# A change to a kernel

A Trainium2 kernel in Tile. Each change is traced through the code before it is run; then its result is given, and at the end why.

## The reference

~~~python
import jax, jax.numpy as jnp
from jax import lax
import numpy as np
D_MODEL = 1024
BATCH = 1
SEQ = 1024
DEPTH = 1
CHUNK = 64
N_META = 16
Q_BLOCK = 128
EPS = 1e-6
ROPE_THETA = 10000.0
CONV_W = 256
CONV_K = 3
MLA_HEADS = 8
QK_NOPE = 64
QK_ROPE = 32
QK_HEAD = QK_NOPE + QK_ROPE
V_HEAD = 64
MLA_W = MLA_HEADS * V_HEAD
Q_RANK = 256
KV_RANK = 128
RET_HEADS = 4
RET_HEAD = 64
RET_W = RET_HEADS * RET_HEAD
D_MIX = CONV_W + MLA_W + RET_W
IN_SPLITS = (CONV_W, CONV_W, CONV_W, CONV_W, Q_RANK, KV_RANK, QK_ROPE, MLA_W, RET_W, RET_W, RET_W, RET_W)
D_IN = int(np.sum(IN_SPLITS))
IN_OFFSETS = tuple(int(o) for o in np.cumsum(IN_SPLITS)[:-1])
kernel_name = "hybrid_conv_mla_retention_trunk"
def rms_norm(x, w):
    xf = x.astype(jnp.float32)
    y = xf * lax.rsqrt(jnp.mean(xf * xf, axis=-1, keepdims=True) + EPS)
    return (y * w.astype(jnp.float32)).astype(x.dtype)
def rope_tables(n_pos, dim, dtype):
    inv = 1.0 / (ROPE_THETA ** (jnp.arange(0, dim, 2, dtype=jnp.float32) / dim))
    ang = jnp.arange(n_pos, dtype=jnp.float32)[:, None] * inv[None, :]
    return jnp.cos(ang).astype(dtype), jnp.sin(ang).astype(dtype)
def apply_rope(x, cos, sin):
    x1, x2 = jnp.split(x, 2, axis=-1)
    c = cos[:, None, :]
    s = sin[:, None, :]
    return jnp.concatenate([x1 * c - x2 * s, x1 * s + x2 * c], axis=-1)
def chunk_ids(n):
    pos = jnp.arange(n)
    return jnp.where(pos < N_META, 0, 1 + (pos - N_META) // CHUNK)
def short_conv_mixer(xin, b, c, z, conv_w, conv_b):
    L = xin.shape[1]
    u = jnp.pad(c * xin, ((0, 0), (CONV_K - 1, 0), (0, 0)))
    y = conv_b
    for j in range(CONV_K):
        y = y + u[:, j:j + L] * conv_w[j]
    return b * y * jax.nn.silu(z)
def mla_mixer(c_q, c_kv, k_rope, z, q_a_norm, w_uq, kv_a_norm, w_ukv, q_norm, k_norm, cos, sin):
    B, L, _ = c_q.shape
    q = (rms_norm(c_q, q_a_norm) @ w_uq).reshape(B, L, MLA_HEADS, QK_HEAD)
    kv = (rms_norm(c_kv, kv_a_norm) @ w_ukv).reshape(B, L, MLA_HEADS, QK_NOPE + V_HEAD)
    k_nope, v = kv[..., :QK_NOPE], kv[..., QK_NOPE:]
    k_r = jnp.broadcast_to(k_rope[:, :, None, :], (B, L, MLA_HEADS, QK_ROPE))
    k = jnp.concatenate([k_nope, k_r], axis=-1)
    q = rms_norm(q, q_norm)
    k = rms_norm(k, k_norm)
    q = jnp.concatenate([q[..., :QK_NOPE], apply_rope(q[..., QK_NOPE:], cos, sin)], axis=-1)
    k = jnp.concatenate([k[..., :QK_NOPE], apply_rope(k[..., QK_NOPE:], cos, sin)], axis=-1)
    Lp = -(-L // Q_BLOCK) * Q_BLOCK
    pad = ((0, 0), (0, Lp - L), (0, 0), (0, 0))
    q = jnp.pad(q, pad)
    k = jnp.pad(k, pad)
    v = jnp.pad(v, pad)
    cid = chunk_ids(Lp)
    n_blk = Lp // Q_BLOCK
    q_blocks = q.reshape(B, n_blk, Q_BLOCK, MLA_HEADS, QK_HEAD).transpose(1, 0, 2, 3, 4)
    cid_blocks = cid.reshape(n_blk, Q_BLOCK)
    scale = QK_HEAD ** -0.5
    neg = jnp.finfo(jnp.float32).min
    def attend(args):
        qb, qc = args
        s = jnp.einsum('bqhd,bkhd->bhqk', qb, k).astype(jnp.float32) * scale
        mask = cid[None, :] <= qc[:, None]
        s = jnp.where(mask[None, None], s, neg)
        p = jax.nn.softmax(s, axis=-1).astype(v.dtype)
        return jnp.einsum('bhqk,bkhd->bqhd', p, v)
    o = lax.map(attend, (q_blocks, cid_blocks))
    o = o.transpose(1, 0, 2, 3, 4).reshape(B, Lp, MLA_W)[:, :L]
    return o * jax.nn.silu(z)
def retention_mixer(q, k, v, z, ret_norm, cos, sin):
    B, L, _ = q.shape
    dt = q.dtype
    q = apply_rope(q.reshape(B, L, RET_HEADS, RET_HEAD), cos, sin)
    k = apply_rope(k.reshape(B, L, RET_HEADS, RET_HEAD), cos, sin) * (RET_HEAD ** -0.5)
    v = v.reshape(B, L, RET_HEADS, RET_HEAD)
    front = CHUNK - N_META
    back = (-(front + L)) % CHUNK
    pad = ((0, 0), (front, back), (0, 0), (0, 0))
    n_chk = (front + L + back) // CHUNK
    qc = jnp.pad(q, pad).reshape(B, n_chk, CHUNK, RET_HEADS, RET_HEAD)
    kc = jnp.pad(k, pad).reshape(B, n_chk, CHUNK, RET_HEADS, RET_HEAD)
    vc = jnp.pad(v, pad).reshape(B, n_chk, CHUNK, RET_HEADS, RET_HEAD)
    log_g = jnp.log1p(-jnp.exp2(-5.0 - jnp.arange(RET_HEADS, dtype=jnp.float32)))
    idx = jnp.arange(CHUNK, dtype=jnp.float32)
    intra_decay = jnp.exp(log_g[:, None, None] * jnp.abs(idx[:, None] - idx[None, :])).astype(dt)
    kv_decay = jnp.exp(log_g[:, None] * (CHUNK - 1.0 - idx)[None, :]).astype(dt)
    q_decay = jnp.exp(log_g[:, None] * (idx + 1.0)[None, :]).astype(dt)
    chunk_decay = jnp.exp(log_g * CHUNK).astype(dt)
    s = jnp.einsum('bnchd,bnmhd->bnhcm', qc, kc) * intra_decay
    o_intra = jnp.einsum('bnhcm,bnmhd->bnchd', s, vc)
    kv = jnp.einsum('bnmhd,hm,bnmhe->nbhde', kc, kv_decay, vc)
    def step(state, kv_n):
        return state * chunk_decay[None, :, None, None] + kv_n, state
    _, prev = lax.scan(step, jnp.zeros_like(kv[0]), kv)
    o_cross = jnp.einsum('bnchd,nbhde->bnche', qc, prev) * q_decay.T[None, None, :, :, None]
    o = (o_intra + o_cross).reshape(B, n_chk * CHUNK, RET_HEADS, RET_HEAD)[:, front:front + L]
    o = rms_norm(o, ret_norm).reshape(B, L, RET_W)
    return o * jax.nn.silu(z)
def setup_inputs(seed: int = 0) -> dict:
    key = jax.random.key(seed)
    ks = jax.random.split(key, 16)
    f32 = jnp.float32
    def nrm(k, shape, scale):
        return jax.random.normal(k, shape, f32) * scale
    def gain(k, shape):
        return 1.0 + 0.05 * jax.random.normal(k, shape, f32)
    return {
        "x": jax.random.normal(ks[0], (BATCH, SEQ, D_MODEL), f32),
        "meta_tokens": nrm(ks[1], (N_META, D_MODEL), 1.0),
        "ln_w": gain(ks[2], (DEPTH, D_MODEL)),
        "w_in": nrm(ks[3], (DEPTH, D_MODEL, D_IN), D_MODEL ** -0.5),
        "w_out": nrm(ks[4], (DEPTH, D_MIX, D_MODEL), D_MIX ** -0.5),
        "conv_w": nrm(ks[5], (DEPTH, CONV_K, CONV_W), CONV_K ** -0.5),
        "conv_b": nrm(ks[6], (DEPTH, CONV_W), 0.02),
        "q_a_norm": gain(ks[7], (DEPTH, Q_RANK)),
        "w_uq": nrm(ks[8], (DEPTH, Q_RANK, MLA_HEADS * QK_HEAD), Q_RANK ** -0.5),
        "kv_a_norm": gain(ks[9], (DEPTH, KV_RANK)),
        "w_ukv": nrm(ks[10], (DEPTH, KV_RANK, MLA_HEADS * (QK_NOPE + V_HEAD)), KV_RANK ** -0.5),
        "q_norm": gain(ks[11], (DEPTH, QK_HEAD)),
        "k_norm": gain(ks[12], (DEPTH, QK_HEAD)),
        "ret_norm": gain(ks[13], (DEPTH, RET_HEAD)),
    }
def reference(x, meta_tokens, ln_w, w_in, w_out, conv_w, conv_b, q_a_norm, w_uq, kv_a_norm, w_ukv,
              q_norm, k_norm, ret_norm):
    B = x.shape[0]
    meta = jnp.broadcast_to(meta_tokens[None].astype(x.dtype), (B, N_META, D_MODEL))
    h = jnp.concatenate([meta, x], axis=1)
    L = h.shape[1]
    cos_m, sin_m = rope_tables(L, QK_ROPE, h.dtype)
    cos_r, sin_r = rope_tables(L, RET_HEAD, h.dtype)
    for l in range(DEPTH):
        u = rms_norm(h, ln_w[l])
        (cx, cb, cc, cz, cq, ckv, krope, mz, rq, rk, rv, rz) = jnp.split(u @ w_in[l], IN_OFFSETS, axis=-1)
        y_conv = short_conv_mixer(cx, cb, cc, cz, conv_w[l], conv_b[l])
        y_mla = mla_mixer(cq, ckv, krope, mz, q_a_norm[l], w_uq[l], kv_a_norm[l], w_ukv[l],
                          q_norm[l], k_norm[l], cos_m, sin_m)
        y_ret = retention_mixer(rq, rk, rv, rz, ret_norm[l], cos_r, sin_r)
        y = jnp.concatenate([y_conv, y_mla, y_ret], axis=-1)
        h = h + y @ w_out[l]
    return h[:, N_META:]
_drawn_inputs = setup_inputs
def setup_inputs(seed=0):
    import zlib
    import numpy as np
    out = dict(_drawn_inputs(seed))
    spreads = {}
    factors = {'conv_b': 33.472,
     'q_a_norm': 8.0,
     'kv_a_norm': 8.0,
     'q_norm': 8.0,
     'k_norm': 8.0,
     'ret_norm': 13.873}
    for name, (base, spread) in spreads.items():
        noise = np.random.default_rng([zlib.crc32(name.encode()), seed]).standard_normal(out[name].shape)
        drawn = base * np.exp(spread * noise) if base else spread * noise
        out[name] = __import__('jax').numpy.asarray(drawn.astype(out[name].dtype))
    for name, factor in factors.items():
        out[name] = (out[name] * factor).astype(out[name].dtype)
    return out
~~~

## The kernel

This version passes the check below. Parts that the changes do not touch are left out, as marked.

~~~python
import math
import concourse.bass as bass
import concourse.tile as tile
from concourse import mybir
from concourse.masks import make_identity
F32 = mybir.dt.float32
F32R = mybir.dt.float32r
BF16 = mybir.dt.bfloat16
AF = mybir.ActivationFunctionType
ALU = mybir.AluOpType
AX = mybir.AxisListType
P = 128
D = 1024
KT = D // P
NM = 16
SEQ = 1024
NT = SEQ // P
L = NM + SEQ
H = 8
EPS = 1e-6
BIG = 2.0 ** 100
UNITS = ["mz", "A", "r0", "r1", "c0", "c1"]
UCOLS = {"mz": 512, "A": 416, "r0": 512, "r1": 512, "c0": 512, "c1": 512}
UOFF = {}
# ... lines 25 to 28 left out
WTOT = _o
V_LN, V_QA, V_KVA, V_QN, V_KN, V_CW, V_CB, V_RN = 0, 8, 10, 11, 12, 13, 19, 21
NV = 22
C_TA = 0
C_TB = C_TA + 9 * 32
C_RA = C_TB + 9 * 32
C_RB = C_RA + 9 * 64
C_DT = C_RB + 9 * 64
C_EQ = C_DT + 4 * P
C_KD = C_EQ + 4
C_KM = C_KD + 4
C_G = C_KM + 4
NC_ = C_G + 2
def trunk(tc, ins, outs):
    from contextlib import ExitStack
    nc = tc.nc
    PSUM = bass.MemoryType.PSUM
# ... lines 46 to 48 left out
    def pool(name, bufs=1, **kw):
        st = ExitStack()
        p = st.enter_context(tc.tile_pool(name=name, bufs=bufs, reuse_waits="tile", **kw))
        return p, st.close
    top = ExitStack()
    NA, NW, GA = 4, 11, 0
    cp = top.enter_context(tc.tile_pool(name="cp", bufs=1))
    wp = top.enter_context(tc.tile_pool(name="wp", bufs=12))
    wsp = top.enter_context(tc.tile_pool(name="wsp", bufs=3))
    hp_pool = top.enter_context(tc.tile_pool(name="hpp", bufs=2))
    dp = top.enter_context(tc.tile_pool(name="dp", bufs=1, space=bass.MemoryType.DRAM))
    vxe = cp.tile([P, 3, 9], F32, name="vxe")
    q_s = dp.tile([NT, P, 768], F32, name="q_s")
    k_s = dp.tile([NT, P, 768], F32, name="k_s")
    v_s = dp.tile([L, 512], F32, name="v_s")
    mz_s = dp.tile([4, P, SEQ], F32, name="mz_s")
    y_s = dp.tile([4, P, SEQ], F32, name="y_s")
    p_s = dp.tile([2, SEQ, 512], F32, name="p_s")
    vec = cp.tile([P, NV], F32, name="vec")
    wrow = cp.tile([P, 128], F32, name="wrow")
    ident = cp.tile([P, P], F32, name="ident")
    make_identity(nc, ident)
    acts = cp.tile([P, 1], F32, name="acts")
    half_neg = cp.tile([P, 16], F32, name="half_neg")
    nc.gpsimd.memset(half_neg, -0.5)
    ones = cp.tile([P, P], F32, name="ones")
    nc.gpsimd.memset(ones, 1.0)
    vx = cp.tile([P, 9], F32, name="vx")
    r = cp.tile([P, 9], F32, name="r")
    kmh = cp.tile([96, H, NM], F32R, name="kmh")
    kml = cp.tile([96, H, NM], F32R, name="kml")
    wqk = cp.tile([P, 1], F32, name="wqk")
    def rsqrt(out, in_, n, rows=P):
        nc.gpsimd.tensor_tensor(out, in_, half_neg[:rows, :n], op=ALU.pow)
    def split(hi, lo, src, scale=None, lo_eng=None):
        if scale is None:
            nc.scalar.copy(hi, src)
            (lo_eng or nc.vector).tensor_tensor(lo, src, hi.bitcast(F32), op=ALU.subtract)
        else:
            nc.scalar.activation(hi, src, AF.Copy, scale=scale)
            nc.vector.scalar_tensor_tensor(lo, src, scale, hi.bitcast(F32), op0=ALU.mult, op1=ALU.subtract)
    def mm3(out, l_, r_, first, last):
        for i, (x_, y_) in enumerate(((l_[0], r_[0]), (l_[0], r_[1]), (l_[1], r_[0]))):
            nc.tensor.matmul(out, lhsT=x_, rhs=y_, start=first and i == 0, stop=last and i == 2)
    def load_w(u, k, eng=None, between=None):
        n = UCOLS[u]
        st = wsp.tile([P, 512], F32, tag="ws", name=f"ws_{u}{k}")
        o = UOFF[u] + k * n
        (eng or nc.sync).dma_start(st[:, :n], win_d[:, o:o + n])
        if between:
            between()
        hi = wp.tile([P, 512], F32R, tag="wh", name=f"wh_{u}{k}")
        lo = wp.tile([P, 512], F32R, tag="wl", name=f"wl_{u}{k}")
        split(hi[:, :n], lo[:, :n], st[:, :n], lo_eng=nc.gpsimd if k % 3 == 2 else nc.vector)
        return hi, lo
    def tok(t):
        return (0, NM) if t == 8 else (NM + t * P, P)
    pend, now, born = [], [0], [0]
    def later(fn):
        pend.append((born[0], fn))
    def step():
        now[0] += 1
        due = sorted(pend, key=lambda e: e[0])
        pend.clear()
        for born[0], fn in due:
            fn()
        born[0] = now[0]
# ... lines 116 to 118 left out
    conp, close_con = pool("conp", side="right")
    con = conp.tile([P, NC_], F32, name="con")
    tabs = conp.tile([P, 4, 9, 32], F32, name="tabs")
    xap, close_xa = pool("xap", side="right")
    HA = NM + SEQ // 2
    XA, XB = [], []
    def X(k, lo_, n):
        src, o = (XA, lo_) if lo_ < HA else (XB, lo_ - HA)
        return [x[:, o:o + n] for x in src[k]]
    def work(tag, name, dtype=F32):
        if tag in ("t0", "t1", "t2"):
            return wkc.tile([P, 512], dtype, tag=tag, name=name, bufs=2 if tag == "t1" else 3)
        return wka.tile([P, 512], dtype, tag=tag, name=name)
    def hk(name):
        return hp_pool.tile([P, 1536], F32, tag="k", name=name)
    rb = xbp.tile([P, L], F32, name="rb")
    with tc.tile_pool(name="ps0", bufs=1, space=PSUM, reuse_waits="tile") as ps0:
        warm = work("t3", "warm")[:, :256]
        nc.vector.memset(warm, 0.0)
        warm2 = ps0.tile([P, 512], F32, tag="rps", name="warm2", bufs=2)
# ... lines 139 to 141 left out
        def rest(b, g, a, ks=range(KT)):
            for k in ks:
                mm3(a, [w[:, b * P:b * P + P] for w in wmz[k]], X(k, NM + g * 512, 512), k == 0, k == KT - 1)
        accs = {bg: ps0.tile([P, 512], F32, name=f"mz{bg[0]}{bg[1]}") for bg in ((2, 1), (2, 0), (1, 1), (1, 0), (0, 1), (0, 0))}
        wmz = []
        for k in range(KT):
            st = hp_pool.tile([P, 1536], F32, tag="kq"[k % 2], name=f"xs{k}")
# ... lines 149 to 157 left out
            def split_x(src, p, o, n, c):
                x = [p.tile([P, n], F32R, name=f"x{c}{i}{k}") for i in "hl"]
                split(x[0], x[1], st[:, o:o + n], scale=ln)
                src.append(x)
            def first():
                nc.sync.dma_start(st[:, HA:], xT_d[:, NV + HA:NV + L])
                split_x(XA, xap, 0, HA, "a")
# ... lines 165 to 174 left out
        ssh = cp.tile([P, 2, 9], F32, name="ssh")
        nc.gpsimd.memset(ssh, float(D // 2))
        for g, ts_ in enumerate(((0, 1, 2, 3), (4, 5, 6, 7), (8,))):
# ... lines 178 to 196 left out
        def r_row(g):
            dg = work("t2", f"dg{g}").rearrange("p (t q) -> p t q", t=4)
            rps = ps0.tile([P, 512], F32, tag="rps", name=f"rps{g}", bufs=2)
            nc.vector.tensor_tensor(dg, ident[:, None, :].to_broadcast([P, 4, P]),
                                    r[:, 4 * g:4 * g + 4, None].to_broadcast([P, 4, P]), op=ALU.mult)
            nc.tensor.matmul(rps, lhsT=ones, rhs=dg.rearrange("p t q -> p (t q)"), start=True, stop=True)
            nc.vector.tensor_copy(rb[:, NM + g * 512:NM + g * 512 + 512], rps)
# ... lines 204 to 209 left out
        for g in range(2):
            accs[3, g] = ps0.tile([P, 512], F32, tag="rps", name=f"mz3{g}", bufs=2)
# ... lines 212 to 226 left out
    def pst(tag, name):
        return (psj if tag == "pj" else psw).tile([P, 512], F32, tag=tag, name=name)
# ... lines 229 to 231 left out
    uq = [hp_pool.tile([P, 2, 768], F32R, tag="q", name=f"uq{i}") for i in range(2)]
    uk = [hp_pool.tile([P, 2, 512], F32R, tag="v", name=f"uk{i}") for i in range(2)]
    for i, (src, u_, j, sc) in enumerate([(wuq_d[:, 0, :], uq, 0, V_QA), (wuq_d[:, 1, :], uq, 1, V_QA + 1),
                                          (wukv_d[:, :512], uk, 0, V_KVA), (wukv_d[:, 512:], uk, 1, V_KVA)]):
        n = src.shape[-1]
        st = wka.tile([P, 768], F32, tag="sq", name=f"ust{i}", bufs=1)
# ... lines 238 to 245 left out
    def small(tag, name, n):
        return wka.tile([P, n], F32, tag=tag, name=name)
    def a_proj(t):
        t0, rows = tok(t)
        c0 = 0 if t != 8 else 256
        ps = pst("pj", f"A{t}")
        for k in range(KT):
            mm3(ps[:rows, c0:416], X(k, t0, rows), [w[:, c0:416] for w in wA[k]], k == 0, k == KT - 1)
        later(lambda: a_lat(t, ps))
    def a_lat(t, ps):
        _, rows = tok(t)
        R = slice(0, rows)
        isq = t != 8
        c0 = 0 if isq else 256
# ... lines 260 to 262 left out
        b0 = c0 // P
# ... lines 264 to 284 left out
    def a_up(t, ckv, ct, ss, m, kro):
        _, rows = tok(t)
        R = slice(0, rows)
# ... lines 288 to 319 left out
        sq = wka.tile([P, 768], F32, tag="sq", name=f"qsq{t}", bufs=1)
        for j in range(2):
            nc.scalar.copy(qo[:, 4 * j:4 * j + 4], qps[j][:, :384].rearrange("p (h d) -> p h d", h=4))
        qr = wka.tile([P, 2, H, 32], F32, tag="qr", name=f"qr{t}", bufs=1)
# ... lines 324 to 337 left out
    def a_meta(ko):
        kp = pst("a", "kmp")
        for h in range(H):
            nc.tensor.transpose(out=kp[:96, h * NM:h * NM + NM], in_=ko[:NM, h], identity=ident[:NM, :NM])
        split(kmh, kml, kp[:96, :H * NM].rearrange("p (h m) -> p h m", h=H))
    def r_meta():
        dg = work("t2", "dg2")
        rps = pst("a", "rps2")
        nc.vector.tensor_scalar(dg[:NM, :NM], ident[:NM, :NM], r[:NM, 8:9], None, op0=ALU.mult)
        nc.tensor.matmul(rps[:, :NM], lhsT=ones[:NM], rhs=dg[:NM, :NM], start=True, stop=True)
        nc.vector.tensor_copy(rb[:, :NM], rps[:, :NM])
    for t in [8] + list(range(NT)):
# ... lines 350 to 353 left out
        if t == 3:
            wr = [[load_w("r0", k) for k in range(KT)]]
    rA = con[:, C_RA:C_RB].rearrange("p (t d) -> p t d", t=9)
    rB = con[:, C_RB:C_DT].rearrange("p (t d) -> p t d", t=9)
    DT = con[:, C_DT:C_EQ].rearrange("p (h c) -> p h c", h=4)
    state = [cp.tile([P, P], F32, name=f"state{u}") for u in range(2)]
    for u in range(2):
        nc.gpsimd.memset(state[u], 0.0)
    oz = {}
    def r_proj(u, t):
        t0, rows = tok(t)
        cs = slice(0, 512) if t != 8 else slice(128, 384)
        ps = pst("pj", f"r{u}_{t}")
        for k in range(KT):
            mm3(ps[:rows, cs], X(k, t0, rows), [w[:, cs] for w in wr[u][k]], k == 0, k == KT - 1)
        later(lambda: r_rope(u, t, ps))
    def r_rope(u, t, ps):
        _, rows = tok(t)
        R = slice(0, rows)
        isq = t != 8
        cs = slice(0, 512) if isq else slice(128, 384)
        rtf = work("t0", f"rt{u}_{t}")
        rt = rtf.rearrange("p (a d) -> p a d", a=8)
# ... lines 377 to 386 left out
        kw = wka.tile([P, 2, 64], F32, tag="kw", name=f"kw{u}_{t}")
        kd0 = (C_KD if isq else C_KM) + 2 * u
        for j in range(2):
            nc.gpsimd.tensor_scalar(kw[R, j], qk[R, 2 + j], con[R, kd0 + j:kd0 + j + 1], 1.0, op0=ALU.mult, op1=ALU.mult)
        qs = None
        if isq:
            tp = pst("a", f"rtp{u}_{t}")
            for j in range(2):
                nc.tensor.transpose(out=tp[:, j * P:j * P + P], in_=qk[:, 2 * j:2 * j + 2], identity=ident)
            qs = work("t2", f"qs{u}_{t}").rearrange("p (a q) -> p a q", a=4)
            nc.scalar.copy(qs[:, :2], tp[:, :256].rearrange("p (a q) -> p a q", a=2))
            if t % 4 == 0:
                oz[u, t // 4] = (work("t3", f"osb{u}_{t}"), work("t4", f"zsb{u}_{t}"))
            zs = oz[u, t // 4][1].rearrange("p (t d) -> p t d", t=4)[:, t % 4]
            nc.scalar.activation(zs, rtf[:, 384:], AF.Tanh, scale=0.5)
            nc.vector.scalar_tensor_tensor(zs, zs, 1.0, rtf[:, 384:], op0=ALU.add, op1=ALU.mult)
        later(lambda: r_score(u, t, rt, qs, kw))
    def r_score(u, t, rt, qs, kw):
        _, rows = tok(t)
        R = slice(0, rows)
        stt = state[u]
        if t != 8:
            sp = [pst("b", f"rsp{u}_{t}_{j}") for j in range(2)]
            for j in range(2):
                js = slice(64 * j, 64 * j + 64)
                nc.tensor.matmul(sp[j][:, :P], lhsT=qs[js, 1], rhs=qs[js, 0], start=True, stop=True)
                nc.vector.tensor_tensor(qs[:, 2 + j], sp[j][:, :P], DT[:, 2 * u + j], op=ALU.mult)
            op = pst("c", f"rop{u}_{t}")
            nc.tensor.matmul(op[:, :P], lhsT=qs[:, 0], rhs=stt, start=True, stop=False)
            later(lambda: r_out(u, t, rt, qs, op))
        if t != NT - 1:
            up = pst("a", f"rup{u}_{t}")
            for j in range(2):
                nc.tensor.matmul(up[64 * j:64 * j + 64, :64], lhsT=kw[R, j], rhs=rt[R, 4 + j], start=True, stop=True)
            for j in range(2):
                js = slice(64 * j, 64 * j + 64)
                nc.vector.scalar_tensor_tensor(stt[js, js], stt[js, js], con[js, C_G + u:C_G + u + 1], up[js, :64],
                                               op0=ALU.mult, op1=ALU.add)
    def r_out(u, t, rt, qs, op):
        for j in range(2):
            nc.tensor.matmul(op[:, 64 * j:64 * j + 64], lhsT=qs[:, 2 + j], rhs=rt[:, 4 + j], start=False, stop=j == 1)
        osb, zsb = oz[u, t // 4]
        nc.scalar.copy(osb[:, (t % 4) * P:(t % 4) * P + P], op[:, :P])
        if t % 4 == 3:
            r_norm(u, t, osb, zsb)
    def r_norm(u, t, osb, zsb):
# ... lines 433 to 437 left out
        so = wka.tile([P, 4, 2], F32, tag="so", name=f"so{u}_{t}")
# ... lines 439 to 445 left out
        def fin():
            yp = pst("a", f"yp{u}_{t}")
            for j in range(4):
                nc.tensor.transpose(out=yp[:, j * P:j * P + P], in_=yr[:, j * P:j * P + P], identity=ident)
            nc.scalar.copy(yt, yp)
            g = t // 4
            nc.sync.dma_start(y_s[2 + u][:, g * 512:g * 512 + 512], yt)
# ... lines 453 to 462 left out
    def feat(u, b, lo_, n, name):
        pp = pst("pj", name)
        for k in range(KT):
            mm3(pp[:, :n], [w[:, b * P:b * P + P] for w in wc[u][k]], X(k, lo_, n), k == 0, k == KT - 1)
        step()
        return pp
    def load_pair(hp):
        qt = hp_pool.tile([P, NT, 192], F32, tag="q", name=f"q{hp}")
        kt = hp_pool.tile([P, NT, 192], F32, tag="k", name=f"k{hp}")
        vt = hp_pool.tile([P, NT, 128], F32, tag="v", name=f"v{hp}")
        nc.sync.dma_start(kt, k_s.rearrange("t p c -> p t c")[:, :, hp * 192:hp * 192 + 192])
        nc.sync.dma_start(qt, q_s.rearrange("t p c -> p t c")[:, :, hp * 192:hp * 192 + 192])
        nc.sync.dma_start(vt, v_s[:SEQ, hp * 128:hp * 128 + 128].rearrange("(b p) c -> p b c", p=P))
        return qt, kt, vt
# ... lines 477 to 494 left out
        yv = work("t0", f"yv{u}_{g}")
# ... lines 496 to 507 left out
        nc.gpsimd.tensor_tensor(yv, yv, z, op=ALU.mult)
        nc.gpsimd.tensor_tensor(yv, yv, rg, op=ALU.mult)
        cy[u, g] = yv
    def conv_cb(u, g):
        yv = cy[u, g]
        pb = feat(u, 2, NM + g * 512, 512, f"cb{u}_{g}")
        nc.vector.tensor_tensor(yv, pb, yv, op=ALU.mult)
        nc.sync.dma_start(y_s[u][:, g * 512:g * 512 + 512], yv)
# ... lines 516 to 522 left out
    pairs = [load_pair(0)]
    def load_wo(k, g):
        wh = wp.tile([P, 512], F32R, tag="wh", name=f"woh{k}_{g}")
        wl = wp.tile([P, 512], F32R, tag="wl", name=f"wol{k}_{g}")
        st = at1.tile([P, 512], F32, tag="wst", name=f"wos{k}_{g}", bufs=4)
        nc.sync.dma_start(st, wout_d[:, k, g * 512:g * 512 + 512])
        wo[k, g] = (wh, wl)
        def cut():
            if k >= 6:
                nc.gpsimd.tensor_scalar(st, st, vec[:, V_RN:V_RN + 1], 1.0, op0=ALU.mult, op1=ALU.mult)
            split(wh, wl, st, lo_eng=nc.gpsimd)
        return cut
    wo, Y = {}, {}
    LA = 4
    FILL = [[0, 0, 1, 2, 2, 3, 3, 4], [0, 1, 3, 3, 4, 5, 6, 7]] + [[0, 1, 2, 3, 3, 5, 6, 7]] * 5 + [[0, 1, 2, 3, 5, 6, 6, 7]]
    PACE = [8 * h + t for h in range(H) for t in FILL[h]]
    QK = (3, 3, 4, 4)
    ON_DVE = ((4, 4), (5, 4), (6, 4), (7, 4))
    PM_DVE = (1, 2, 3)
# ... lines 542 to 545 left out
    LP = L + 4
    kp_, close_kp = pool("kp", side="right")
    at1, close_at1 = pool("at1", 3, side="right")
    ps1, close_ps1 = pool("ps1", space=PSUM)
    kT = [[kp_.tile([104, LP], F32R, name=f"kt{i}{s}") for s in "hl"] for i in range(2)]
    qT = [[kp_.tile([104, SEQ], F32R, name=f"qt{i}{s}") for s in "hl"] for i in range(2)]
    msk = at1.tile([P, LP], F32, tag="pr", name="msk")
    nc.sync.dma_start(msk[96:104, :SEQ], ins["qmask"])
    msk2 = at1.tile([P, LP], F32, tag="pr", name="msk2")
    nc.sync.dma_start(msk2[96:104], ins["kmask"])
    for i in range(2):
        nc.vector.tensor_copy(qT[i][0][96:104], msk[96:104, :SEQ])
        nc.vector.tensor_copy(kT[i][0][96:104], msk2[96:104])
        for j in range(2):
            nc.gpsimd.memset(kT[i][j][:96, L:].bitcast(mybir.dt.uint32), 0)
        nc.gpsimd.memset(qT[i][1][96:104].bitcast(mybir.dt.uint32), 0)
        nc.gpsimd.memset(kT[i][1][96:104].bitcast(mybir.dt.uint32), 0)
    late = {}
    pm = [at1.tile([P, 4, 32], F32, name=f"pm{i}", bufs=1) for i in range(2)]
    for i in range(2):
        nc.gpsimd.memset(pm[i], 0.0)
    def pst(tag, name):
        if tag == "s":
            return ps1.tile([P, 1024], F32, tag=tag, name=name, bufs=2)
        if tag == "pj":
            return psj.tile([P, 512], F32, tag=tag, name=name)
        if tag == "tr" or "ps2" not in late:
            return ps1.tile([P, 512], F32, tag="tr", name=name, bufs=2)
        return late["ps2"].tile([P, 512], F32, tag="f" if tag == "f" else "x", name=name)
    if True:
        def qk_t(h, g, which):
            qt, kt, _ = pairs[h // 2]
            cs = slice(96 * (h % 2), 96 * (h % 2) + 96)
            tp = pst("tq", f"{'qk'[which]}Tp{h}_{g}")
            src = (qt, kt)[which]
            for j in range(4):
                nc.tensor.transpose(out=tp[:96, j * P:j * P + P], in_=src[:, 4 * g + j, cs], identity=ident)
            if which == 0:
                gs = slice(g * 512, g * 512 + 512)
                split(qT[h % 2][0][:96, gs], qT[h % 2][1][:96, gs], tp[:96], scale=wqk[:96])
            else:
                gs = slice(NM + g * 512, NM + g * 512 + 512)
                if g == 0:
                    for i, m_ in enumerate((kmh, kml)):
                        nc.gpsimd.tensor_copy(kT[h % 2][i][:96, :NM], m_[:, h].bitcast(F32))
                split(kT[h % 2][0][:96, gs], kT[h % 2][1][:96, gs], tp[:96])
        prs, pts = {}, {}
        def score(h, t):
            ts_ = slice(t * P, t * P + P)
            nk = NM + P * (t + 1)
            nb = -(-nk // 512)
            w = 2 * (-(-nk // (2 * nb)))
            sm = at1.tile([P, 12], F32, tag="smx", name=f"smx{h}_{t}", bufs=LA + 1)
            chunks = []
            for i in range(0, nb, 2):
                n = min(2, nb - i)
                sp = pst("s", f"S{h}_{t}_{i}").rearrange("p (b c) -> p b c", b=2)
                for j in range(n):
                    mm3(sp[:, j, :w], [q[:, ts_] for q in qT[h % 2]], [k[:, (i + j) * w:(i + j) * w + w] for k in kT[h % 2]], True, True)
                nc.vector.tensor_reduce(sm[:, i // 2:i // 2 + 1], sp[:, :n, :w], axis=AX.XY, op=ALU.max, negate=True)
                chunks.append((sp[:, :n, :w], i * w, (i + n) * w, n))
            nch = len(chunks)
            mx = sm[:, 0:1]
            if nch > 1:
                nc.vector.tensor_reduce(sm[:, 4:5], sm[:, :nch], axis=AX.X, op=ALU.min)
                mx = sm[:, 4:5]
            pr = (at1 if (h * NT + t) % (LA + 1) < 3 else late["at2"]).tile([P, LP], F32, tag="pr", name=f"pr{h}_{t}")
            for i, (sp, c0, c1, n) in enumerate(chunks):
                e = nc.scalar.activation(pr[:, c0:c1].rearrange("p (b c) -> p b c", b=n), sp, AF.Exp, bias=mx, accum_out=sm[:, 5 + i:6 + i])
            late["act"] = e.ins
            sm_ = sm[:, 5:6]
            if nch > 1:
                nc.vector.tensor_reduce(sm[:, 8:9], sm[:, 5:5 + nch], axis=AX.X, op=ALU.add)
                sm_ = sm[:, 8:9]
            nc.vector.reciprocal(sm[:, 9:10], sm_)
            nc.gpsimd.tensor_scalar(pm[(2 * h + t // 4) % 2][:, t % 4, :NM], pr[:, nk - NM:nk], sm[:, 9:10], 1.0, op0=ALU.mult, op1=ALU.mult)
            nc.gpsimd.tensor_scalar(pr[:, :nk - NM], pr[:, :nk - NM], sm[:, 9:10], 1.0, op0=ALU.mult, op1=ALU.mult)
            prs[h, t] = pr
        def p_t(h, t):
            g, tt = t // 4, t % 4
            if tt == 0:
                pts[h, g] = late["ptp"].tile([P, 4 * g + 4, 4, P], F32, tag=f"pt{g}", name=f"pt{h}_{g}")
            pt, pr = pts[h, g], prs.pop((h, t))
            for b0 in range(0, t + 1, 4):
                nb = min(4, t + 1 - b0)
                tp = pst("tr", f"pTp{h}_{t}_{b0}")
                for b in range(nb):
                    c0 = (b0 + b) * P
                    tr_ = nc.tensor.transpose(out=tp[:, b * P:b * P + P], in_=pr[:, c0:c0 + P], identity=ident)
                late["pe"] = tr_.ins
                src = tp[:, :nb * P].rearrange("p (b q) -> p b q", q=P)
                if (t, b0) in ON_DVE:
                    nc.vector.tensor_copy(pt[:, b0:b0 + nb, tt], src)
                else:
                    nc.scalar.copy(pt[:, b0:b0 + nb, tt], src)
            if tt == 3:
                par = (2 * h + g) % 2
                tp = pst("tr", f"mTp{h}_{g}")
                nc.tensor.transpose(out=tp[:, :P], in_=pm[par].rearrange("p t m -> p (t m)"), identity=ident)
                for i in range(4):
                    ms = slice(32 * i, 32 * i + 32)
                    if i in PM_DVE:
                        nc.vector.tensor_copy(late["ptm"][par][ms, i], tp[ms, 64:P])
                    else:
                        nc.scalar.copy(late["ptm"][par][ms, i], tp[ms, 64:P])
        def attend(h, g):
            hp, hh = h // 2, h % 2
            nj = 4 * g + 4
            pt, vt = pts.pop((h, g)), pairs[hp][2]
            op = pst("o", f"o{h}_{g}")
            pick = (slice(0, 4, 3), slice(1, 3))
            for b in range(nj):
                src = pt[:, b].rearrange("p (a t) (c q) -> p a (t c) q", a=2, c=2)
                lv = vt[:, b, 64 * hh:64 * hh + 64]
                j = max(0, b - 4 * g)
                for cg in range(2):
                    one = (3, 2)[cg]
                    parts = [((slice(0, 2), pick[cg]), 0, 256)] if j == 0 else []
                    if j == 1:
                        parts.append(((0, one), 64, 128))
                    if j in (1, 2):
                        parts.append(((1, pick[cg]), 128, 256))
                    if j == 3:
                        parts.append(((1, one), 192, 256))
                    for (i_, c_), c0, c1 in parts:
                        nc.tensor.matmul(op[64 * cg:64 * cg + 64, c0:c1], lhsT=lv, rhs=src[:, i_, c_], start=b == 0, stop=False)
            for cg in range(2):
                nc.tensor.matmul(op[64 * cg:64 * cg + 64, :256].rearrange("p (a c q) -> p a c q", a=2, q=64)[:, :, 1 - cg],
                                 lhsT=vr[:, g, 64 * h:64 * h + 64], rhs=late["ptm"][(2 * h + g) % 2][:, 1 - cg::2],
                                 start=False, stop=True)
            yv = ym[hp][64 * hh:64 * hh + 64, 512 * g:512 * g + 512].rearrange("p (a c q) -> p a c q", a=2, q=64)
            for cg in range(2):
                ys = yv[:, :, pick[cg]]
                nc.vector.tensor_tensor(ys, op[64 * cg:64 * cg + 64, :256].rearrange("p (a c q) -> p a c q", a=2, q=64), ys, op=ALU.mult)
        ysp = {}
        def y_split(t):
            src = wsp.tile([P, 512], F32, tag="ws", name=f"ysrc{t}")
            nc.sync.dma_start(src.rearrange("p (k q) -> p k q", k=4), y_s.rearrange("k p q -> p k q")[:, :, t * P:t * P + P])
            ysp[t] = [at1.tile([P, 4, P], F32R, tag=f"y{c}", name=f"y{c}{t}", bufs=2) for c in "hl"]
            split(ysp[t][0], ysp[t][1], src.rearrange("p (k q) -> p k q", k=4), lo_eng=nc.gpsimd)
        def partial(t, g, i):
            if i == 0:
                late["acc"] = pst("f", f"part{t}_{g}")
            mm3(late["acc"], [y[:, i] for y in ysp[t]], wo[(0, 1, 6, 7)[i], g], i == 0, i == 3)
            if i == 3:
                xt = wsp.tile([P, 512], F32, tag="ws", name=f"xp{t}_{g}")
                nc.sync.dma_start(xt, x_d[t * P:t * P + P, g * 512:g * 512 + 512])
                nc.vector.scalar_tensor_tensor(xt, late["acc"], 0.5, xt, op0=ALU.mult, op1=ALU.add)
                late["sp"] = nc.sync.dma_start(p_s[g, t * P:t * P + P], xt).ins
        seq = [(h, t) for h in range(H) for t in range(NT)]
# ... lines 696 to 718 left out
    ymp = top.enter_context(tc.tile_pool(name="ymp", bufs=1, reuse_waits="tile"))
    ym = [ymp.tile([P, SEQ], F32, name=f"ym{i}") for i in range(4)]
    for i in range(4):
        nc.sync.dma_start(ym[i], mz_s[i])
    late["at2"], close_at2 = pool("at2", LA - 2)
    late["ptp"], close_ptp = pool("ptp")
    late["ptm"] = [late["ptp"].tile([P, 4, 64], F32, name=f"ptm{i}") for i in range(2)]
    vr = late["ptp"].tile([P, 2, 512], F32, name="vr")
    for x in late["ptm"] + [vr]:
        nc.gpsimd.memset(x, 0.0)
    for i in range(8):
        nc.sync.dma_start(vr[32 * (i % 4):32 * (i % 4) + NM, i // 4], v_s[P * (i + 1):P * (i + 1) + NM])
    late["ps2"], close_ps2 = pool("ps2", space=PSUM, side="right")
    for t in range(3, LA):
        score(0, t)
    for n in range(len(seq) + 1):
        if n + LA < len(seq):
            score(*seq[n + LA])
        if n < len(seq):
            h, t = seq[n]
            p_t(h, t)
            if t == 0 and h in (0, 2, 4):
                pairs.append(load_pair(h // 2 + 1))
            for i, a in enumerate(QK):
                if h + 2 < H and t == a:
                    qk_t(h + 2, *((0, 1), (0, 0), (1, 1), (1, 0))[i])
        if 1 <= n and seq[n - 1][1] % 4 == 3:
            attend(seq[n - 1][0], seq[n - 1][1] // 4)
        if n < len(seq):
            h, t = seq[n]
            if n < 4 or h == 6 and t >= 4 or h == 7 and t >= 6:
                with tc.issue_after(late["act"]):
                    cuts.pop(0)()
            if (h, t // 4) in ((6, 0), (7, 1)):
                with tc.issue_after(late["sp"]):
                    cuts.append(load_wo(2 + t % 4, h - 6))
            if h in (6, 7) and t == 6:
                Y[h - 4] = [hp_pool.tile([P, 1536], F32R, tag=c, name=f"y{c}{h}")[:, :SEQ] for c in "qk"]
                split(Y[h - 4][0], Y[h - 4][1], ym[h - 6])
            for m in range(8 * NT):
                if PACE[m] == n:
# ... lines 760 to 768 left out
    if True:
        accs = [psum.tile([P, 512], F32, tag=f"o{i}", name=f"out0_{i}") for i in range(NT)]
        while cuts:
            cuts.pop(0)()
        def finish(t, g, acc, c0=0, c1=512):
            n = c1 - c0
            xt = oo.tile([P, 512], F32, tag="xr", name=f"xr{g}_{t}_{c0}")[:, :n]
            nc.sync.dma_start(xt, p_s[g, t * P:t * P + P, c0:c1])
            ot = oo.tile([P, 512], F32, tag="ot", name=f"ot{g}_{t}_{c0}")[:, :n]
            nc.vector.scalar_tensor_tensor(ot, acc[:, c0:c1], 0.5, xt, op0=ALU.mult, op1=ALU.add)
            nc.scalar.dma_start(out_d[t * P:t * P + P, g * 512 + c0:g * 512 + c1], ot)
        for k in range(2, 6):
            if k >= 4:
                Y[k] = [yo.tile([P, SEQ], F32R, name=f"y{s}{k}") for s in "hl"]
# ... lines 783 to 787 left out
        for t in range(NT):
            acc = psum.tile([P, 512], F32, tag=f"o{t}", name=f"out1_{t}")
            for c0, c1 in ((0, 256), (256, 512)) if t == NT - 1 else ((0, 512),):
# ... lines 791 to 793 left out
                acc = psum.tile([P, 512], F32, tag="o0", name="out1_8") if (t, c0) == (NT - 1, 0) else None
# ... lines 795 to 801 left out
    def tiles(a):
        o = np.zeros((P, 9, a.shape[1]), f)
        o[:, :8] = a[NM:].reshape(8, P, -1).transpose(1, 0, 2)
        o[:NM, 8] = a[:NM]
        return o.reshape(P, -1)
# ... lines 807 to 830 left out
def _layout(a):
    import numpy as np
    f = np.float32
    A = {k: np.asarray(v) for k, v in a.items()}
# ... lines 835 to 866 left out
def kernel(**inputs):
    import numpy as np
    import concourse.bacc as bacc
    from concourse.bass_utils import run_bass_kernel_spmd
    arrays = _layout(inputs)
    nc = bacc.Bacc("TRN2", target_bir_lowering=False, num_devices=1)
    ins = {k: nc.dram_tensor(f"in_{k}", v.shape, F32, kind="ExternalInput").ap() for k, v in arrays.items()}
    outs = {"out": nc.dram_tensor("out_0", (SEQ, D), F32, kind="ExternalOutput").ap()}
    with tile.TileContext(nc, schedule_with_timeline_sim=True) as tc:
        trunk(tc, ins, outs)
    res = run_bass_kernel_spmd(nc, [{f"in_{k}": v for k, v in arrays.items()}], core_ids=[0])
    return res.results[0]["out_0"].reshape(1, SEQ, D)
~~~

## The check

Each version is built for the chip and then run in the instruction-level simulator with its race detector on. The run must end, and the outputs must be finite and agree with the reference within bounds. A version can fail by a data race, a semaphore race, a deadlock, NaN or inf, wrong values, a read of memory that it has not written, or a refusal by the build. The simulator fills memory that was never written with NaN and refuses most reads of bytes that still belong to an earlier tile. Tile gives a tile its slot at its first write; tiles of one tag take their slots in the order in which the code first writes them, while other ready work may be reordered; a deadlock over slots is found when the kernel is built. The race detector takes semaphore waits and drains, with what follows from them, as order. Queue order serves between TensorE's matmuls and transposes, except in the row-tile case below; on another engine it does not order a compute instruction's write after an earlier compute instruction's read, whatever the distance. It also counts as data races, when nothing orders them, two engines on one PSUM bank and 32-partition quadrant, reads included; two matmuls from different row tiles of one tiling mode into one bank and quadrant; and two Pool instructions in which different Q7 cores both read or both write the same 16 partitions, the cores being counted from each operand's start partition. A wait on an engine's compute instruction covers its earlier compute instructions. Most reads of SBUF or PSUM bytes last written under another tensor's name are refused, padding included.

## Change 1, to the kernel above

~~~diff
--- before.py
+++ after.py
@@ -89,7 +89,8 @@
             nc.vector.scalar_tensor_tensor(lo, src, scale, hi.bitcast(F32), op0=ALU.mult, op1=ALU.subtract)
     def mm3(out, l_, r_, first, last):
         for i, (x_, y_) in enumerate(((l_[0], r_[0]), (l_[0], r_[1]), (l_[1], r_[0]))):
-            nc.tensor.matmul(out, lhsT=x_, rhs=y_, start=first and i == 0, stop=last and i == 2)
+            m = nc.tensor.matmul(out, lhsT=x_, rhs=y_, start=first and i == 0, stop=last and i == 2)
+        return m.ins
     def load_w(u, k, eng=None, between=None):
         n = UCOLS[u]
         st = wsp.tile([P, 512], F32, tag="ws", name=f"ws_{u}{k}")
@@ -359,6 +360,9 @@
     state = [cp.tile([P, P], F32, name=f"state{u}") for u in range(2)]
     for u in range(2):
         nc.gpsimd.memset(state[u], 0.0)
+    qbd = [conp.tile([P, 2, P], F32, name=f"qbd{i}") for i in range(3)]
+    for x in qbd:
+        nc.gpsimd.memset(x, 0.0)
     oz = {}
     def r_proj(u, t):
         t0, rows = tok(t)
@@ -395,6 +399,10 @@
                 nc.tensor.transpose(out=tp[:, j * P:j * P + P], in_=qk[:, 2 * j:2 * j + 2], identity=ident)
             qs = work("t2", f"qs{u}_{t}").rearrange("p (a q) -> p a q", a=4)
             nc.scalar.copy(qs[:, :2], tp[:, :256].rearrange("p (a q) -> p a q", a=2))
+            qb = qbd[(u * NT + t) % 3]
+            for j in range(2):
+                js = slice(64 * j, 64 * j + 64)
+                nc.scalar.copy(qb[js, j], tp[js, :P])
             if t % 4 == 0:
                 oz[u, t // 4] = (work("t3", f"osb{u}_{t}"), work("t4", f"zsb{u}_{t}"))
             zs = oz[u, t // 4][1].rearrange("p (t d) -> p t d", t=4)[:, t % 4]
@@ -406,21 +414,19 @@
         R = slice(0, rows)
         stt = state[u]
         if t != 8:
-            sp = [pst("b", f"rsp{u}_{t}_{j}") for j in range(2)]
-            for j in range(2):
-                js = slice(64 * j, 64 * j + 64)
-                nc.tensor.matmul(sp[j][:, :P], lhsT=qs[js, 1], rhs=qs[js, 0], start=True, stop=True)
-                nc.vector.tensor_tensor(qs[:, 2 + j], sp[j][:, :P], DT[:, 2 * u + j], op=ALU.mult)
+            sp = pst("b", f"rsp{u}_{t}")[:, :2 * P].rearrange("p (j q) -> p j q", j=2)
+            nc.tensor.matmul(sp, lhsT=qs[:, 1], rhs=qbd[(u * NT + t) % 3], start=True, stop=True)
+            nc.vector.tensor_tensor(qs[:, 2:], sp, DT[:, 2 * u:2 * u + 2], op=ALU.mult)
             op = pst("c", f"rop{u}_{t}")
             nc.tensor.matmul(op[:, :P], lhsT=qs[:, 0], rhs=stt, start=True, stop=False)
             later(lambda: r_out(u, t, rt, qs, op))
         if t != NT - 1:
             up = pst("a", f"rup{u}_{t}")
-            for j in range(2):
-                nc.tensor.matmul(up[64 * j:64 * j + 64, :64], lhsT=kw[R, j], rhs=rt[R, 4 + j], start=True, stop=True)
+            nc.tensor.matmul(up[:, :P], lhsT=kw[R].rearrange("p j d -> p (j d)"),
+                             rhs=rt[R, 4:6].rearrange("p j d -> p (j d)"), start=True, stop=True)
             for j in range(2):
                 js = slice(64 * j, 64 * j + 64)
-                nc.vector.scalar_tensor_tensor(stt[js, js], stt[js, js], con[js, C_G + u:C_G + u + 1], up[js, :64],
+                nc.vector.scalar_tensor_tensor(stt[js, js], stt[js, js], con[js, C_G + u:C_G + u + 1], up[js, js],
                                                op0=ALU.mult, op1=ALU.add)
     def r_out(u, t, rt, qs, op):
         for j in range(2):
@@ -533,37 +539,33 @@
             split(wh, wl, st, lo_eng=nc.gpsimd)
         return cut
     wo, Y = {}, {}
-    LA = 4
+    LA = 3
     FILL = [[0, 0, 1, 2, 2, 3, 3, 4], [0, 1, 3, 3, 4, 5, 6, 7]] + [[0, 1, 2, 3, 3, 5, 6, 7]] * 5 + [[0, 1, 2, 3, 5, 6, 6, 7]]
     PACE = [8 * h + t for h in range(H) for t in FILL[h]]
     QK = (3, 3, 4, 4)
-    ON_DVE = ((4, 4), (5, 4), (6, 4), (7, 4))
-    PM_DVE = (1, 2, 3)
+    LAG = 4
     close_wka()
     close_xa()
     close_con()
     close_psw()
-    LP = L + 4
+    LP, LQ = L + 4, L + NM
     kp_, close_kp = pool("kp", side="right")
     at1, close_at1 = pool("at1", 3, side="right")
     ps1, close_ps1 = pool("ps1", space=PSUM)
     kT = [[kp_.tile([104, LP], F32R, name=f"kt{i}{s}") for s in "hl"] for i in range(2)]
     qT = [[kp_.tile([104, SEQ], F32R, name=f"qt{i}{s}") for s in "hl"] for i in range(2)]
-    msk = at1.tile([P, LP], F32, tag="pr", name="msk")
+    msk = at1.tile([P, LQ], F32, tag="pr", name="msk")
     nc.sync.dma_start(msk[96:104, :SEQ], ins["qmask"])
-    msk2 = at1.tile([P, LP], F32, tag="pr", name="msk2")
-    nc.sync.dma_start(msk2[96:104], ins["kmask"])
+    msk2 = at1.tile([P, LQ], F32, tag="pr", name="msk2")
+    nc.sync.dma_start(msk2[96:104, :LP], ins["kmask"])
     for i in range(2):
         nc.vector.tensor_copy(qT[i][0][96:104], msk[96:104, :SEQ])
-        nc.vector.tensor_copy(kT[i][0][96:104], msk2[96:104])
+        nc.vector.tensor_copy(kT[i][0][96:104], msk2[96:104, :LP])
         for j in range(2):
             nc.gpsimd.memset(kT[i][j][:96, L:].bitcast(mybir.dt.uint32), 0)
         nc.gpsimd.memset(qT[i][1][96:104].bitcast(mybir.dt.uint32), 0)
         nc.gpsimd.memset(kT[i][1][96:104].bitcast(mybir.dt.uint32), 0)
     late = {}
-    pm = [at1.tile([P, 4, 32], F32, name=f"pm{i}", bufs=1) for i in range(2)]
-    for i in range(2):
-        nc.gpsimd.memset(pm[i], 0.0)
     def pst(tag, name):
         if tag == "s":
             return ps1.tile([P, 1024], F32, tag=tag, name=name, bufs=2)
@@ -601,7 +603,7 @@
                 n = min(2, nb - i)
                 sp = pst("s", f"S{h}_{t}_{i}").rearrange("p (b c) -> p b c", b=2)
                 for j in range(n):
-                    mm3(sp[:, j, :w], [q[:, ts_] for q in qT[h % 2]], [k[:, (i + j) * w:(i + j) * w + w] for k in kT[h % 2]], True, True)
+                    late["pe"] = mm3(sp[:, j, :w], [q[:, ts_] for q in qT[h % 2]], [k[:, (i + j) * w:(i + j) * w + w] for k in kT[h % 2]], True, True)
                 nc.vector.tensor_reduce(sm[:, i // 2:i // 2 + 1], sp[:, :n, :w], axis=AX.XY, op=ALU.max, negate=True)
                 chunks.append((sp[:, :n, :w], i * w, (i + n) * w, n))
             nch = len(chunks)
@@ -609,7 +611,8 @@
             if nch > 1:
                 nc.vector.tensor_reduce(sm[:, 4:5], sm[:, :nch], axis=AX.X, op=ALU.min)
                 mx = sm[:, 4:5]
-            pr = (at1 if (h * NT + t) % (LA + 1) < 3 else late["at2"]).tile([P, LP], F32, tag="pr", name=f"pr{h}_{t}")
+            pr = (at1 if (h * NT + t) % (LA + 1) < 3 else late["at2"]).tile([P, LQ], F32, tag="pr", name=f"pr{h}_{t}")
+            nc.gpsimd.memset(pr[64:, nk:nk + NM], 0.0)
             for i, (sp, c0, c1, n) in enumerate(chunks):
                 e = nc.scalar.activation(pr[:, c0:c1].rearrange("p (b c) -> p b c", b=n), sp, AF.Exp, bias=mx, accum_out=sm[:, 5 + i:6 + i])
             late["act"] = e.ins
@@ -618,65 +621,64 @@
                 nc.vector.tensor_reduce(sm[:, 8:9], sm[:, 5:5 + nch], axis=AX.X, op=ALU.add)
                 sm_ = sm[:, 8:9]
             nc.vector.reciprocal(sm[:, 9:10], sm_)
-            nc.gpsimd.tensor_scalar(pm[(2 * h + t // 4) % 2][:, t % 4, :NM], pr[:, nk - NM:nk], sm[:, 9:10], 1.0, op0=ALU.mult, op1=ALU.mult)
-            nc.gpsimd.tensor_scalar(pr[:, :nk - NM], pr[:, :nk - NM], sm[:, 9:10], 1.0, op0=ALU.mult, op1=ALU.mult)
+            nc.gpsimd.tensor_scalar(pr[:, :nk], pr[:, :nk], sm[:, 9:10], 1.0, op0=ALU.mult, op1=ALU.mult)
             prs[h, t] = pr
+        tds = {}
         def p_t(h, t):
-            g, tt = t // 4, t % 4
-            if tt == 0:
-                pts[h, g] = late["ptp"].tile([P, 4 * g + 4, 4, P], F32, tag=f"pt{g}", name=f"pt{h}_{g}")
-            pt, pr = pts[h, g], prs.pop((h, t))
-            for b0 in range(0, t + 1, 4):
-                nb = min(4, t + 1 - b0)
-                tp = pst("tr", f"pTp{h}_{t}_{b0}")
-                for b in range(nb):
-                    c0 = (b0 + b) * P
-                    tr_ = nc.tensor.transpose(out=tp[:, b * P:b * P + P], in_=pr[:, c0:c0 + P], identity=ident)
-                late["pe"] = tr_.ins
-                src = tp[:, :nb * P].rearrange("p (b q) -> p b q", q=P)
-                if (t, b0) in ON_DVE:
-                    nc.vector.tensor_copy(pt[:, b0:b0 + nb, tt], src)
-                else:
-                    nc.scalar.copy(pt[:, b0:b0 + nb, tt], src)
-            if tt == 3:
-                par = (2 * h + g) % 2
-                tp = pst("tr", f"mTp{h}_{g}")
-                nc.tensor.transpose(out=tp[:, :P], in_=pm[par].rearrange("p t m -> p (t m)"), identity=ident)
+            p, odd = divmod(t, 2)
+            nk, d0, nd = NM + P * (t + 1), t * odd, 4 * p + 3
+            pr = prs.pop((h, t))
+            if not odd:
+                pts[h, p] = late["ptp"].tile([P, 4, nd, 32], F32, tag=f"pt{p}", name=f"pt{h}_{p}")
+                if t >= 4:
+                    tds[p] = late["ptp"].tile([P, 4, nd, 32], F32, tag=f"td{p}", name=f"td{h}_{p}")
+            if t < 4:
+                tp = pst("tr", f"pTp{h}_{t}")
+                for b in range(t + 1):
+                    late["pe"] = nc.tensor.transpose(out=tp[:, b * P:b * P + P], in_=pr[:, b * P:b * P + P], identity=ident).ins
+                nc.scalar.copy(pts[h, p][:, :, d0:d0 + t + 1].rearrange("p i d q -> p d i q"),
+                               tp[:, :P * (t + 1)].rearrange("p (d i q) -> p d i q", i=4, q=32))
+            else:
+                nc.vector.transpose(tds[p][:, :, d0:d0 + t + 1].rearrange("p m d q -> p d m q"),
+                                    pr[:, :nk - NM].rearrange("p (d m k) -> p d m k", m=4, k=32))
+            par, r = (2 * h + t // 4) % 2, 32 * (t % 4)
+            for i in (2, 3):
+                nc.vector.transpose(late["ptm"][par][r:r + 32, t % 4, 32 * i - 64:32 * i - 32], pr[32 * i:32 * i + 32, nk - NM:nk + NM])
+            if t >= 4 and odd:
                 for i in range(4):
-                    ms = slice(32 * i, 32 * i + 32)
-                    if i in PM_DVE:
-                        nc.vector.tensor_copy(late["ptm"][par][ms, i], tp[ms, 64:P])
-                    else:
-                        nc.scalar.copy(late["ptm"][par][ms, i], tp[ms, 64:P])
+                    for m in range(4):
+                        nc.sync.dma_start(pts[h, p][32 * m:32 * m + 32, i], tds[p][32 * i:32 * i + 32, m])
         def attend(h, g):
             hp, hh = h // 2, h % 2
-            nj = 4 * g + 4
-            pt, vt = pts.pop((h, g)), pairs[hp][2]
-            op = pst("o", f"o{h}_{g}")
-            pick = (slice(0, 4, 3), slice(1, 3))
-            for b in range(nj):
-                src = pt[:, b].rearrange("p (a t) (c q) -> p a (t c) q", a=2, c=2)
+            vt = pairs[hp][2]
+            op = pst("o", f"o{h}_{g}")[:, :256].rearrange("p (a t j q) -> p a t j q", a=2, t=2, j=2)
+            half = [slice(64 * cg, 64 * cg + 64) for cg in range(2)]
+            for b in range(4 * g + 4):
                 lv = vt[:, b, 64 * hh:64 * hh + 64]
-                j = max(0, b - 4 * g)
-                for cg in range(2):
-                    one = (3, 2)[cg]
-                    parts = [((slice(0, 2), pick[cg]), 0, 256)] if j == 0 else []
-                    if j == 1:
-                        parts.append(((0, one), 64, 128))
-                    if j in (1, 2):
-                        parts.append(((1, pick[cg]), 128, 256))
-                    if j == 3:
-                        parts.append(((1, one), 192, 256))
-                    for (i_, c_), c0, c1 in parts:
-                        nc.tensor.matmul(op[64 * cg:64 * cg + 64, c0:c1], lhsT=lv, rhs=src[:, i_, c_], start=b == 0, stop=False)
+                for a in range(2):
+                    n = 2 * (2 * g + a) + 1
+                    t0 = max(0, b - n + 1)
+                    if t0 > 1:
+                        continue
+                    src = pts[h, 2 * g + a]
+                    for cg in range(2):
+                        x = src[:, cg::2, b + n * t0:b + n + 1:n].rearrange("p j t q -> p t j q")
+                        nc.tensor.matmul(op[half[cg], a, t0:], lhsT=lv, rhs=x, start=b == a == 0, stop=False)
             for cg in range(2):
-                nc.tensor.matmul(op[64 * cg:64 * cg + 64, :256].rearrange("p (a c q) -> p a c q", a=2, q=64)[:, :, 1 - cg],
-                                 lhsT=vr[:, g, 64 * h:64 * h + 64], rhs=late["ptm"][(2 * h + g) % 2][:, 1 - cg::2],
+                nc.tensor.matmul(op[half[cg], :, :, 1], lhsT=vrs[hp][:, g, 64 * hh:64 * hh + 64],
+                                 rhs=late["ptm"][(2 * h + g) % 2][:, :, 32 * cg:32 * cg + 32].rearrange("p (a t) q -> p a t q", a=2),
                                  start=False, stop=True)
-            yv = ym[hp][64 * hh:64 * hh + 64, 512 * g:512 * g + 512].rearrange("p (a c q) -> p a c q", a=2, q=64)
+            yv = ym[hp][64 * hh:64 * hh + 64, 512 * g:512 * g + 512].rearrange("p (t j c q) -> p c t j q", j=2, c=2, q=32)
             for cg in range(2):
-                ys = yv[:, :, pick[cg]]
-                nc.vector.tensor_tensor(ys, op[64 * cg:64 * cg + 64, :256].rearrange("p (a c q) -> p a c q", a=2, q=64), ys, op=ALU.mult)
+                nc.vector.tensor_tensor(yv[:, cg], op[half[cg]].rearrange("p a t j q -> p (a t) j q"), yv[:, cg], op=ALU.mult)
+        vrs = {}
+        def load_rest(hp):
+            vrs[hp] = late["ptp"].tile([P, 2, P], F32, tag="vr", name=f"vr{hp}", bufs=2)
+            nc.gpsimd.memset(vrs[hp], 0.0)
+            for g in range(2):
+                r0 = P * (4 * g + 1)
+                for i in range(4):
+                    nc.sync.dma_start(vrs[hp][32 * i:32 * i + NM, g], v_s[r0 + P * i:r0 + P * i + NM, P * hp:P * hp + P])
         ysp = {}
         def y_split(t):
             src = wsp.tile([P, 512], F32, tag="ws", name=f"ysrc{t}")
@@ -723,15 +725,13 @@
     late["at2"], close_at2 = pool("at2", LA - 2)
     late["ptp"], close_ptp = pool("ptp")
     late["ptm"] = [late["ptp"].tile([P, 4, 64], F32, name=f"ptm{i}") for i in range(2)]
-    vr = late["ptp"].tile([P, 2, 512], F32, name="vr")
-    for x in late["ptm"] + [vr]:
+    for x in late["ptm"]:
         nc.gpsimd.memset(x, 0.0)
-    for i in range(8):
-        nc.sync.dma_start(vr[32 * (i % 4):32 * (i % 4) + NM, i // 4], v_s[P * (i + 1):P * (i + 1) + NM])
+    load_rest(0)
     late["ps2"], close_ps2 = pool("ps2", space=PSUM, side="right")
     for t in range(3, LA):
         score(0, t)
-    for n in range(len(seq) + 1):
+    for n in range(len(seq) + LAG):
         if n + LA < len(seq):
             score(*seq[n + LA])
         if n < len(seq):
@@ -739,11 +739,12 @@
             p_t(h, t)
             if t == 0 and h in (0, 2, 4):
                 pairs.append(load_pair(h // 2 + 1))
+                load_rest(h // 2 + 1)
             for i, a in enumerate(QK):
                 if h + 2 < H and t == a:
                     qk_t(h + 2, *((0, 1), (0, 0), (1, 1), (1, 0))[i])
-        if 1 <= n and seq[n - 1][1] % 4 == 3:
-            attend(seq[n - 1][0], seq[n - 1][1] // 4)
+        if n >= LAG and seq[n - LAG][1] % 4 == 3:
+            attend(seq[n - LAG][0], seq[n - LAG][1] // 4)
         if n < len(seq):
             h, t = seq[n]
             if n < 4 or h == 6 and t >= 4 or h == 7 and t >= 6:
~~~

### Trace

1. Hunks in order.
- `mm3` returns its last matmul's `.ins`.
- `qbd`: three [P,2,P] F32 tiles in `conp`, zeroed, then filled in `r_rope` by two ACT copies.
- `r_score`: one score matmul over 128 rows into one "b" tile, and one state matmul, read as `up[js, js]`.
- `LA` 4 to 3; `QK` stays (3,3,4,4); `LAG = 4` is new; `ON_DVE`, `PM_DVE` and `pm` go.
- `pr`, `msk`, `msk2` get width `LQ` = 1056; `msk2` is sliced to `:LP`.
- `score`: sets `late["pe"]`, adds a Pool memset of `pr[64:, nk:nk+NM]`, and does one scaling over `:nk`.
- `p_t`: PE transposes for t<4, otherwise DVE 32x32 transposes into `tds` plus 16 DMAs; `ptm` by DVE.
- `attend`: new indexing; `vrs` per pair, tag "vr", bufs=2.
- Main loop: `attend` trails by 4 steps; `load_rest` sits beside `load_pair`; `for t in range(3, LA)` becomes empty.

2. Retention scores. `qb[js, j]` takes `tp[js, :P]`, the transposed q of head j on rows 64j; the other half is zero from the memset. With `lhsT=qs[:, 1]`, column (j,q) sums k_j·q_j over rows 64j only, as before. `qs[:, 2:]` and `DT[:, 2u:2u+2]` are both [P,2,128]. The matmul has 256 fp32 columns, within one bank. All of `qbd` is written before it is read. The three buffers rotate, and Tile's access tracking orders their reuse. Closed.

3. State update. `kw[R]` as (j d) against `rt[R, 4:6]` gives a 128x128 product; its diagonal blocks `up[js, js]` are the former per-head results. For t = 8, K = 16 rows and both operands are written on those rows. Closed.

4. Widths in `score`. For t=0..6, nb·w equals nk (144, 272, 400, 528, 656, 784, 912). For t=7, nk=1040, nb=3, w=348, so Exp writes 1044 columns, four of them over the memset. The memset ends at 1056 = LQ. Are columns nk..nk+16 defined where `pr[32*i:32*i+32, nk-NM:nk+NM]` reads them? i is 2 or 3, partitions 64..127, exactly the memset's rows. The memset begins at partition 64 while the scaling begins at 0; slot reuse goes through the DVE or PE readers, which waited on Pool. Closed for widths and slot reuse.

5. `p_t` layout. nd = 4p+3; the even tile takes d=0..2p, the odd tile starts at d0=2p+1 and ends at 4p+2. For p=3: 0..6 and 7..14, nd=15. The DVE transpose gives td[32i+k, m, d, q] = pr[32i+q, 128d+32m+k]; the DMA moves it to pt[32m+k, i, d, q]. That is key 32m+k against query 32i+q, the same layout as the t<4 path. The 16 (i,m) pairs cover the whole tile. Closed by indices.

6. `attend`. n = 2(2g+a)+1; the slice `b+n*t0 : b+n+1 : n` gives d=b and n+b for b<n, and 2n alone for b=n. For g=1, a=1: n=7, b=7 gives 14 = nd-1. Query = 64j+32cg+q agrees with `"p (t j c q) -> p c t j q"`. `start=b == a == 0` clears the bank bits of that half's quadrants; a=1's first matmul finds clear bits and overwrites, an idiom the Trainium skill's PSUM page states for disjoint columns. The rest rows 32i..32i+15 of `vrs` meet the same rows of `ptm`; the rest of `vrs` is zero. Closed.

7. Delayed `attend` and slots. `attend(h,0)` falls at (h,7) and `attend(h,1)` at (h+1,3). `pts[h+1,0]`, `pts[h+1,1]` are rewritten at t=0 and 2, after (h,7); `pts[h+1,2]` has its first write, by DMA, at t=5, after t=3. `ptm[0]` is rewritten at (h+1,0), `ptm[1]` at (h+1,4). All follow their readers.

8. Does "vr" deadlock? `load_rest(2)` at n=16 wants the slot of `vrs[0]`, still read by `attend(1,1)` at n=19. Its memset gets the slot only after that, while other ready Pool work may pass. `attend(1,1)` needs `pts[1,2]`, `pts[1,3]` (DMAs at n=13, 15) and `vrs[0]`, not `vrs[2]`. The "x" PSUM tile of `qk_t` at n=19 needs only q and k of pair 2, loaded ahead of v. No cycle is seen.

9. `pr` and `smx` slots. Outstanding rows are n..n+3: four; at1 has three, at2 has LA-2=1, and the modulus is LA+1=4. `smx` has 4. Closed.

10. SBUF in the attention phase. ptp: old 24576+2048+4096 = 30720; new 18432+13312+2048+2048 = 35840, so +5120. at2 falls by 8352-4224 = 4128, at1's `pr` grows by 144, `pm` frees 1024, `smx` frees 48. Net is about +64 bytes before padding; with rows padded to 32 bytes it is -32. In the earlier phase `qbd` adds 3072 bytes; that total cannot be formed because pool lines are left out.

11. What else leaned on LA = 4? `kT[h % 2]` and `qT[h % 2]` have two buffers, so heads h and h+2 share one. The refill is `if h + 2 < H and t == a: qk_t(h + 2, ...)` with a from `QK = (3, 3, 4, 4)`. The entries are k g=0 and q g=0 at t=3, then k g=1 and q g=1 at t=4. Does every score of head h come before that?
- Before, LA=4: step n=(h,3) begins with `score(*seq[n + LA])` = score(h,7), the head's last, and only then refills. Correct.
- Now, LA=3: step n=(h,3) begins with score(h,6). Then `qk_t(h+2, 0, 1)` writes `kT[h % 2][..][:96, 16:528]` with head h+2's keys; the g==0 branch also rewrites the 16 meta columns from `kmh[:, h+2]`. Then `qT` columns 0..511 are rewritten.
- Step n=(h,4) begins with score(h,7): queries 896..1023 are still head h's, but keys 0..527 now belong to head h+2, while 528..1039 belong to head h.

12. Could Tile restore the order? `kT` is allocated once per parity under `kt{i}{s}`, not per head; the dependencies follow trace order, so score(h,7) is made to wait for the new bytes. It is a properly ordered read of the wrong data, neither a race nor an unwritten read. With h=0: n=3 runs score(0,6), then writes head 2's keys to `kT[0]`; n=4 runs score(0,7) on them. The same happens for h=0..5; heads 6 and 7 have no refill.

13. Size of the error: 128 of 1024 tokens, six of eight heads, with about half the logits from an unrelated head. q_norm and k_norm are scaled by 8, so the softmax is sharp and foreign keys change it substantially. The maximum is taken over the same scores, so Exp stays bounded and the values finite.

14. Ranking: the early refill of `kT` is certain on every schedule, since it follows from program order. The space of `qbd` and the builder's acceptance of the DVE transposes with differing start partitions remain only possible. The forecast is a completed run with finite but wrong outputs in the last 128 tokens.

Verdict before the run: it gives wrong values (chance of passing: 3 in 100).

### Result

The version gave wrong values.

~~~text
output 0 (1, 1024, 1024): relative error 2.151e-01 (under 2e-2 is asked for); farthest at (0, 912, 828): 14.076709747314453 for -3.968723773956299
~~~

## Trying a fix

Step 11 found it: with `LA = 3`, `QK = (3, 3, 4, 4)` refills `kT` and `qT` before `score(h, 7)` is traced. The message's token 912 lies in that query block, 896 to 1023, and 2.151e-01 against 2e-2 is its finite error.

~~~diff
--- before.py
+++ after.py
@@ -543,5 +543,5 @@
     FILL = [[0, 0, 1, 2, 2, 3, 3, 4], [0, 1, 3, 3, 4, 5, 6, 7]] + [[0, 1, 2, 3, 3, 5, 6, 7]] * 5 + [[0, 1, 2, 3, 5, 6, 6, 7]]
     PACE = [8 * h + t for h in range(H) for t in FILL[h]]
-    QK = (3, 3, 4, 4)
+    QK = (4, 4, 5, 5)
     LAG = 4
     close_wka()
~~~

At step (h,4) `score(h, 7)` is now traced before both refills, and `score(h + 2, 0)` comes only at step (h+1,5), so every refill is in time. No tile or byte is added. The "x" tiles of `qk_t` now follow `attend(h - 1, 1)` at step (h,3) and precede `attend(h, 0)` at (h,7). The remaining risks are a changed schedule and a smaller numerical fault hidden so far; both look modest. Chance of passing: 90 in 100.

The patched version passed the check.

The run confirms that the moved refills cure the fault; the patched version was not run on a chip. No part of the change is given up. The patch moves more than needed: `score(h, 7)` reads `qT` columns 896 to 1023, so the refill of columns 0 to 511 at t=3 harmed nothing, and the two entries at t=4 already came late enough. The printed code shows no other place to mend.

## Why change 1 failed

The rule comes from the code: the bytes of a shared buffer may be refilled only after the last reader of their old contents in program order. Step (h,t) issues the score of row t + LA first, so head h's last score comes at t = 7 - LA. With `LA = 4` in the passing kernel this was t=3, which protected the same `QK`; with `LA = 3` it is t=4. A chip would be harmed too, because the instruction sequence itself asks for the wrong keys.

The trace in hindsight. Step 11 decided it by setting the shorter look-ahead against the unchanged refill steps. Step 12 correctly ruled out a race, since `kT` is one tile per parity and Tile orders accesses as written.

Step 2 leaned on `qk`, whose filling in `r_rope` is left out, and step 13 on a sharp softmax that it did not compute. Step 14's doubts over space for `qbd` and over the vector transposes' start partitions are settled for the build and the simulator: the patched version keeps both. So is step 8's question of a slot deadlock on "vr". Of a chip the pass settles nothing.

To carry over. When a change shortens a software pipeline's look-ahead, recompute where the bytes of each shared buffer have their last reader, and check that every hard-coded refill of those bytes still comes after it in program order, be it later in the same step.
